# Start-up reordering with PE warm-up matmuls, chunk-0 square sums moved to VectorE, a one-transpose softmax reciprocal, and a split final store

A Trainium2 kernel in raw Bass, reviewed for correctness before it was run.

## The reference

~~~python
import math
import jax, jax.numpy as jnp
from jax import lax
import numpy as np
D_MODEL = 1024
BATCH = 1
SEQ = 256
DEPTH = 2
DEC_BATCH = 1
DEC_SEQ = 1024
PAST_LEN = 128
HEAD_DIM = 64
D_MIX = D_MODEL
D_DIL = 3 * D_MIX // 8
D_NA = D_MIX // 4
D_CONV = D_MIX - D_DIL - D_NA
N_DIL_HEADS = D_DIL // HEAD_DIM
N_NA_HEADS = D_NA // HEAD_DIM
D_IN = 3 * D_MIX
CONV_WIDTH = 3
DIL_BRANCHES = ((128, 1), (512, 4), (2048, 16))
DIL_BLOCK = 128
GRID_W = 64
NA_ROWS = 8
NA_COLS = 16
NA_COL_BLOCK = 16
NA_KEY_COLS = 32
ROPE_THETA = 10000.0
D_FF = -(-8 * D_MODEL // (3 * 256)) * 256
RMS_EPS = 1e-6
kernel_name = 'hybrid_bidir_conv_dilated_natten_encoder'
def rmsnorm(x, g):
    xf = x.astype(jnp.float32)
    y = xf * lax.rsqrt(jnp.mean(xf * xf, axis=-1, keepdims=True) + RMS_EPS)
    return (y * g.astype(jnp.float32)).astype(x.dtype)
def rope(x, pos):
    hd = x.shape[-1]
    inv = 1.0 / (ROPE_THETA ** (jnp.arange(0, hd, 2, dtype=jnp.float32) / hd))
    ang = pos[:, None] * inv[None, :]
    cos = jnp.cos(ang)[None, :, None, :]
    sin = jnp.sin(ang)[None, :, None, :]
    x1, x2 = jnp.split(x.astype(jnp.float32), 2, axis=-1)
    out = jnp.concatenate([x1 * cos - x2 * sin, x1 * sin + x2 * cos], axis=-1)
    return out.astype(x.dtype)
def masked_softmax(scores, mask):
    s = jnp.where(mask, scores, -jnp.inf)
    lse = jax.nn.logsumexp(s, axis=-1, keepdims=True)
    return jnp.exp(s - lse), lse[..., 0]
def dilated_branch(q, k, v, window, dilation):
    b, h, s, hd = q.shape
    half = window // (2 * dilation)
    L = s // dilation
    qb = math.gcd(L, DIL_BLOCK)
    nb = L // qb
    klen = qb + 2 * half
    def residues(t):
        return t.reshape(b, h, L, dilation, hd).swapaxes(2, 3)
    qr = residues(q).reshape(b, h, dilation, nb, qb, hd)
    pad = ((0, 0), (0, 0), (0, 0), (half, half), (0, 0))
    kp = jnp.pad(residues(k), pad)
    vp = jnp.pad(residues(v), pad)
    blk = np.arange(nb)
    kk = np.arange(klen)
    qq = np.arange(qb)
    idx = blk[:, None] * qb + kk[None, :]
    kw = kp[:, :, :, idx, :]
    vw = vp[:, :, :, idx, :]
    scores = jnp.einsum('bhrnqe,bhrnke->bhrnqk', qr, kw,
                        preferred_element_type=jnp.float32) * (hd ** -0.5)
    off = kk[None, :] - half - qq[:, None]
    key_pos = idx - half
    mask = (np.abs(off) <= half)[None] & ((key_pos >= 0) & (key_pos < L))[:, None, :]
    p, lse = masked_softmax(scores, mask)
    out = jnp.einsum('bhrnqk,bhrnke->bhrnqe', p.astype(v.dtype), vw,
                     preferred_element_type=jnp.float32)
    out = out.reshape(b, h, dilation, L, hd).swapaxes(2, 3).reshape(b, h, s, hd)
    lse = lse.reshape(b, h, dilation, L).swapaxes(2, 3).reshape(b, h, s)
    return out, lse
def dilated_attention(q, k, v):
    outs, lses = [], []
    for window, dilation in DIL_BRANCHES:
        o, l = dilated_branch(q, k, v, window, dilation)
        outs.append(o)
        lses.append(l)
    w = jax.nn.softmax(jnp.stack(lses, axis=0), axis=0)
    return jnp.einsum('gbhs,gbhse->bhse', w, jnp.stack(outs, axis=0))
def neighbourhood_attention(q, k, v, rpb):
    b, h, s, hd = q.shape
    rows = s // GRID_W
    wr = min(NA_ROWS, rows)
    ncb = GRID_W // NA_COL_BLOCK
    nk = wr * NA_KEY_COLS
    r = np.arange(rows)
    row_start = np.clip(r - wr // 2, 0, rows - wr)
    key_rows = row_start[:, None] + np.arange(wr)
    c0 = np.arange(ncb) * NA_COL_BLOCK
    kc0 = np.clip(c0 - NA_COLS // 2, 0, GRID_W - NA_KEY_COLS)
    key_cols = kc0[:, None] + np.arange(NA_KEY_COLS)
    key_idx = (key_rows[:, None, :, None] * GRID_W
               + key_cols[None, :, None, :]).reshape(rows, ncb, nk)
    kg = k[:, :, key_idx, :]
    vg = v[:, :, key_idx, :]
    qg = q.reshape(b, h, rows, ncb, NA_COL_BLOCK, hd)
    scores = jnp.einsum('bhrcqe,bhrcke->bhrcqk', qg, kg,
                        preferred_element_type=jnp.float32) * (hd ** -0.5)
    qc = c0[:, None] + np.arange(NA_COL_BLOCK)
    col_start = np.clip(qc - NA_COLS // 2, 0, GRID_W - NA_COLS)
    kcol = np.broadcast_to(key_cols[:, None, :], (ncb, wr, NA_KEY_COLS)).reshape(ncb, nk)
    col_ok = (kcol[:, None, :] >= col_start[:, :, None]) & (kcol[:, None, :] < col_start[:, :, None] + NA_COLS)
    drow = np.broadcast_to(key_rows[:, :, None] - r[:, None, None], (rows, wr, NA_KEY_COLS)).reshape(rows, nk)
    dcol = kcol[:, None, :] - qc[:, :, None]
    ri = drow + NA_ROWS - 1
    ci = np.clip(dcol + NA_COLS - 1, 0, 2 * NA_COLS - 2)
    bias = rpb[:, ri[:, None, None, :], ci[None, :, :, :]]
    scores = scores + bias[None].astype(jnp.float32)
    p, _ = masked_softmax(scores, col_ok)
    out = jnp.einsum('bhrcqk,bhrcke->bhrcqe', p.astype(v.dtype), vg,
                     preferred_element_type=jnp.float32)
    return out.reshape(b, h, s, hd)
def short_conv_mixer(gate_b, gate_c, h_in, conv_w):
    u = gate_c * h_in
    conv = lax.conv_general_dilated(
        u, conv_w[:, None, :].astype(u.dtype), window_strides=(1,),
        padding=((CONV_WIDTH // 2, CONV_WIDTH // 2),),
        dimension_numbers=('NWC', 'WIO', 'NWC'), feature_group_count=u.shape[-1])
    return gate_b * conv
def encoder_layer(x, g_pre_mix, w_in, conv_w, rpb, w_out, g_post_mix,
                  g_pre_ffn, w_gate, w_up, w_down, g_post_ffn):
    b, s, _ = x.shape
    hn = rmsnorm(x, g_pre_mix)
    proj = hn @ w_in
    sizes = [D_DIL] * 3 + [D_NA] * 3 + [D_CONV] * 3
    cuts = list(np.cumsum(sizes)[:-1])
    q_d, k_d, v_d, q_n, k_n, v_n, gate_b, gate_c, h_in = jnp.split(proj, cuts, axis=-1)
    pos = jnp.arange(s, dtype=jnp.float32)
    heads = lambda t, n: t.reshape(b, s, n, HEAD_DIM)
    to_bhsd = lambda t: t.transpose(0, 2, 1, 3)
    qd = to_bhsd(rope(heads(q_d, N_DIL_HEADS), pos))
    kd = to_bhsd(rope(heads(k_d, N_DIL_HEADS), pos))
    vd = to_bhsd(heads(v_d, N_DIL_HEADS))
    y_dil = dilated_attention(qd, kd, vd).astype(x.dtype)
    y_dil = y_dil.transpose(0, 2, 1, 3).reshape(b, s, D_DIL)
    qn = to_bhsd(heads(q_n, N_NA_HEADS))
    kn = to_bhsd(heads(k_n, N_NA_HEADS))
    vn = to_bhsd(heads(v_n, N_NA_HEADS))
    y_na = neighbourhood_attention(qn, kn, vn, rpb).astype(x.dtype)
    y_na = y_na.transpose(0, 2, 1, 3).reshape(b, s, D_NA)
    y_conv = short_conv_mixer(gate_b, gate_c, h_in, conv_w)
    mixed = jnp.concatenate([y_dil, y_na, y_conv], axis=-1) @ w_out
    x = x + rmsnorm(mixed, g_post_mix)
    hf = rmsnorm(x, g_pre_ffn)
    f = (jax.nn.silu(hf @ w_gate) * (hf @ w_up)) @ w_down
    return x + rmsnorm(f, g_post_ffn)
def setup_inputs(seed: int = 0) -> dict:
    key = jax.random.key(seed)
    ks = jax.random.split(key, 14)
    nrm = lambda k, shape, scale: jax.random.normal(k, shape, jnp.float32) * scale
    gain = lambda k: 1.0 + 0.05 * jax.random.normal(k, (DEPTH, D_MODEL), jnp.float32)
    return {
        'x_prompt': nrm(ks[0], (BATCH, SEQ, D_MODEL), 1.0),
        'x_sample': nrm(ks[1], (DEC_BATCH, DEC_SEQ, D_MODEL), 1.0),
        'g_pre_mix': gain(ks[2]),
        'w_in': nrm(ks[3], (DEPTH, D_MODEL, D_IN), D_MODEL ** -0.5),
        'conv_w': nrm(ks[4], (DEPTH, CONV_WIDTH, D_CONV), CONV_WIDTH ** -0.5),
        'rpb': nrm(ks[5], (DEPTH, N_NA_HEADS, 2 * NA_ROWS - 1, 2 * NA_COLS - 1), 0.2),
        'w_out': nrm(ks[6], (DEPTH, D_MIX, D_MODEL), D_MIX ** -0.5),
        'g_post_mix': gain(ks[7]),
        'g_pre_ffn': gain(ks[8]),
        'w_gate': nrm(ks[9], (DEPTH, D_MODEL, D_FF), D_MODEL ** -0.5),
        'w_up': nrm(ks[10], (DEPTH, D_MODEL, D_FF), D_MODEL ** -0.5),
        'w_down': nrm(ks[11], (DEPTH, D_FF, D_MODEL), D_FF ** -0.5),
        'g_post_ffn': gain(ks[12]),
    }
def reference(x_prompt, x_sample, g_pre_mix, w_in, conv_w, rpb, w_out, g_post_mix,
              g_pre_ffn, w_gate, w_up, w_down, g_post_ffn):
    y_prompt = x_prompt
    y_sample = x_sample
    for l in range(DEPTH):
        y_prompt = encoder_layer(y_prompt, g_pre_mix[l], w_in[l], conv_w[l], rpb[l], w_out[l],
                                 g_post_mix[l], g_pre_ffn[l], w_gate[l], w_up[l], w_down[l],
                                 g_post_ffn[l])
        y_sample = encoder_layer(y_sample, g_pre_mix[l], w_in[l], conv_w[l], rpb[l], w_out[l],
                                 g_post_mix[l], g_pre_ffn[l], w_gate[l], w_up[l], w_down[l],
                                 g_post_ffn[l])
    return (y_prompt, y_sample)
_drawn_inputs = setup_inputs
def setup_inputs(seed=0):
    import zlib
    import numpy as np
    out = dict(_drawn_inputs(seed))
    spreads = {}
    factors = {}
    for name, (base, spread) in spreads.items():
        noise = np.random.default_rng([zlib.crc32(name.encode()), seed]).standard_normal(out[name].shape)
        drawn = base * np.exp(spread * noise) if base else spread * noise
        out[name] = __import__('jax').numpy.asarray(drawn.astype(out[name].dtype))
    for name, factor in factors.items():
        out[name] = (out[name] * factor).astype(out[name].dtype)
    return out
~~~

## The kernel before

This version passed the check below.

Parts that the change does not touch are left out, as marked.

~~~python
from contextlib import ExitStack
import numpy as np
import concourse.bass as bass
from concourse import mybir
F32 = mybir.dt.float32
F32R = mybir.dt.float32r
ALU = mybir.AluOpType
ACT = mybir.ActivationFunctionType
P = 128
DEPTH = 2
D = 1024
KT = D // P
S_SAMPLE, S_PROMPT = 1024, 256
T = S_SAMPLE + S_PROMPT
CHUNKS = ((0, 512), (512, 512), (1024, 256))
NCH = len(CHUNKS)
TILES = T // P
HD = 64
D_DIL, D_NA, D_CONV = 384, 256, 384
D_IN = 3 * D
D_FF = 2816
FT = D_FF // P
GRID_W, NA_ROWS, NA_COLS = 64, 8, 16
EPS = 1e-6
SCRATCH = 256
MASKED = -1e30
SCALE = HD ** -0.5
TOP = 229247
DIL_UNITS = [(i, h, 0, 8) for i in range(8) for h in range(2)] + \
# ... lines 30 to 38 left out
NA_UNITS = [(i, h) + na_keys(i) for i in range(TILES) for h in range(2)]
NU = len(DIL_UNITS)
NP = NU // 2
BLOCKS = 5
DIL = (0, 1, 2)
LAST = 4
MIXED_ORDER = (0, 1, 2, 3, 5, 6, 7, LAST)
MIXED_PIECES = ((0, 2), (2, 4), (5, 7), (7, 8), (LAST, LAST + 1))
VBANKS = ((0, 0, 4), (1, 4, 4), (3, 8, 2))
FILL_BANK = 7
Y_BANK = 6
COVER_BANKS = (5, 4, FILL_BANK)
SUM_BANK = 7
CONV_AT = (1, 513, S_SAMPLE + 2)
STAGES = FT // 2
END = STAGES - 1
def quads(nkt):
    return [(a, min(4, nkt - a)) for a in range(0, nkt, 4)]
def units_of(b):
    return DIL_UNITS if b in DIL else NA_UNITS
def quad_starts(units):
    starts = [0]
    for u in units:
# ... lines 62 to 76 left out
COVER = (("c", 0), ("b", 0), ("h", 1), ("b", 1), ("c", 2))
FILL = ((("h", 0), ("k", 1), ("q", 1), ("v", 1)),
# ... lines 79 to 82 left out
FILL_FROM = (0, 0, 1, 1, 1)
FILL_WIDTH = ((2, 2, 1) * 4, (2, 2, 1) * 4, (2,) * 9, (2,) * 9, (3,) * 6)
# ... lines 85 to 99 left out
SLOT, WEIGHTS = {}, []
# ... lines 101 to 116 left out
NSLOT = 10
SPLIT_BESIDE = ({0: ("k", 1), 1: ("q", 1), 3: ("v", 1), 6: ("b", 0), 11: ("k", 2), 16: ("q", 2)},
# ... lines 119 to 122 left out
SPLIT = Numbered(WEIGHTS)
# ... lines 124 to 156 left out
GROUP = Numbered(groups())
GU = [g for g in GROUP if g[1] in "gu"]
GU_AT = {g: n for n, g in enumerate(GU)}
DN = [g for g in GROUP if g[1] == "d"]
DN_AT = {g: n for n, g in enumerate(DN)}
OUT = [g for g in GROUP if g[1] == "o"]
YO_DONE = Numbered(OUT)
ACC_DONE = Numbered(DN)
FC = [(L, f, c) for L, kind, f, c in GU if kind == "u"]
GATES = [(L, f, c) for L, kind, f, c in GU if kind == "g"]
GATE, SIG, SGR = Numbered(GATES), Numbered(GATES), Numbered(GATES)
HID, HID_HI, HID_LO = Numbered(FC), Numbered(FC), Numbered(FC)
# ... lines 169 to 175 left out
DRAIN = Numbered(drains())
ROPED = [g for g in DRAIN if g[1] in "kq" and g[2] in DIL]
SWAP, SINE, COSINE, ROPE = Numbered(ROPED), Numbered(ROPED), Numbered(ROPED), Numbered(ROPED)
CONVS = [(L, j, c) for L in range(DEPTH) for j in range(3) for c in range(NCH)]
SCALED_C, SCALED_Y = Numbered(CONVS), Numbered(CONVS)
SPLITS = [(L, p, b, c) for L in range(DEPTH) for b in range(BLOCKS) for c in range(NCH) for p in "kq"]
STACK_HI, STACK_LO = Numbered(SPLITS), Numbered(SPLITS)
EVENTS = [(-1, "x", c) for c in range(NCH)]
# ... lines 184 to 191 left out
SUMMED, MEANT, INVERTED, SPREAD, RSTD = (Numbered(EVENTS) for _ in range(5))
# ... lines 193 to 205 left out
HIGH_PACE = {1: (0, 0, 1, 2, 3, 2, 0, 0), 2: (0, 0, 0, 0, 1, 1, 1, 0)}
SQUARE_PACE = (0, 0, 0, 0, 0, 2, 3, 3)
# ... lines 208 to 213 left out
        order += eight(e, "y", 2) + eight(e, "x", 1) + eight(e, "x", 2)
        e += 1
        order += eight(e, "y", 0) + eight(e, "y", 1)
        if L + 1 < DEPTH:
            order += eight(e, "x", 0) + eight(e, "y", 2) + eight(e, "x", 1) + eight(e, "x", 2)
        else:
            order += eight(e, "y", 2)
    return order
SQUARE = Numbered(squares())
ON_VECTOR = [(-1, "x", 1)] + [(2 * L + 1, "x", 0) for L in range(DEPTH - 1)]
ADD = Numbered([q for q in SQUARE if q[3] and q[:3] not in ON_VECTOR])
ADD_V = Numbered([q for q in SQUARE if q[3] and q[:3] in ON_VECTOR])
Z_STEPS = [q for q in SQUARE if q[1] == "x" and q[0] >= 0]
Z_LAST = [(2 * DEPTH - 1, "x", c, k) for c in range(NCH) for k in range(KT)]
Z_HALF = Numbered(Z_STEPS + Z_LAST)
Z = Numbered(Z_STEPS + Z_LAST)
XHI = Numbered([q for q in SQUARE if q[1] == "x"])
XLO = Numbered([q for q in SQUARE if q[1] == "x"])
TP_BASE = [0]
for nb in range(DEPTH * BLOCKS):
    TP_BASE.append(TP_BASE[-1] + quad_starts(units_of(nb % BLOCKS))[-1])
MIXED = Numbered([(L, c, n) for L in range(DEPTH) for c in range(NCH) for n in range(len(MIXED_PIECES))])
def constants():
# ... lines 237 to 249 left out
    cmask = np.tile(np.where(ok, 0.0, MASKED).astype(f), (2, 1))
    eye_ones = np.concatenate([np.eye(P, dtype=f), np.ones((P, P), f)], 1)
    return np.ascontiguousarray(np.concatenate([cos128, sin128, log, cmask], 1)), eye_ones
def build(nc, xt, w_in, w_out, w_gate, w_up, w_down, gains, conv_w, rpb, tables, small, mixed,
          parked, out):
    with ExitStack() as ctx:
# ... lines 256 to 262 left out
        XH = [place(f"XH{c}", [P, KT, n], F32R) for c, (t0, n) in enumerate(CHUNKS)]
        x_at = at[0]
        XL = [place(f"XL{c}", [P, KT, n], F32R) for c, (t0, n) in enumerate(CHUNKS)]
        X = [place(f"X{c}", [P, KT, n], offset=x_at + KT * t0 * 4) for c, (t0, n) in enumerate(CHUNKS)]
        RS = place("RS", [P, T])
        w_at = at[0]
        at[0] += 5 * 8192
        EYE = place("EYE", [P, 2 * P])
        ident, ones = EYE[:, 0:P], EYE[:, P:2 * P]
        G = place("G", [P, DEPTH * 4 * KT])
        EPSC = place("EPSC", [P, 1])
        TINY = place("TINY", [P, 8])
        RQ, HALF = TINY[:, 0:4], TINY[:, 4:8]
        RI = place("RI", [P, 4])
# ... lines 277 to 279 left out
        WH = [place(f"WH{s}", [P, KT, P], F32R, offset=o) for s, o in enumerate(slots)]
        WL = [place(f"WL{s}", [P, KT, P], F32R, offset=o + 4096) for s, o in enumerate(slots)]
        RAW = [place(f"RAW{s}", [P, KT, P], offset=o + 4096) for s, o in enumerate(slots)]
        QH = place("QH", [P, T], F32R, offset=base)
        QL = place("QL", [P, T], F32R, offset=base + 5120)
        KH = place("KH", [P, T], F32R, offset=base + 10240)
        KL = place("KL", [P, T], F32R, offset=base + 15360)
        V = place("V", [P, TILES, 2, P], F32R, offset=base + 20480)
        YB = place("YB", [P, T], offset=base + 30720)
        TC = place("TC", [P, T + 4], offset=base + 35840)
        PR = place("PR", [P, 2, 1024], offset=base + 40992)
        pt = (w_at + 4 * 8192, base + 49184)
        PT = [place(f"PT{i}", [P, 2, 8, P], F32R, offset=o) for i, o in enumerate(pt)]
        RAW_OF = {part: place("R" + part, [P, T], offset=base + 57376 + 5120 * n)
                  for n, part in enumerate("kqv")}
        TA = place("TA", [P, T + 4], offset=base + 72736)
        SW = place("SW", [P, 512], offset=base + 77888)
        TAB = place("TAB", [P, 2 * T + 1920], offset=base + 79936)
        COS, SIN, LOG = TAB[:, 0:T], TAB[:, T:2 * T], TAB[:, 2 * T:]
        CMASK = place("CMASK", [P, GRID_W], offset=base + 82080)
        EB = place("EB", [P, 2, 14, GRID_W], offset=base + 82976)
        IB = place("IB", [P, 2, 10, GRID_W], offset=base + 90176)
        STAT = place("STAT", [P, 16], offset=base + 97856)
        NM, SM, RC, CW = STAT[:, 0:4], STAT[:, 4:8], STAT[:, 8:12], STAT[:, 12:15]
        YS = place("YS", [P, 2, P], offset=base + 97920)
        YO = [place(f"YO{c}", [P, KT, CHUNKS[c][1]], offset=base + o)
              for c, o in enumerate((0, 16384, 32768))]
        ACC = [place(f"ACC{c}", [P, KT, n], offset=base + KT * t0 * 4) for c, (t0, n) in enumerate(CHUNKS)]
        SQ = {k: place(f"SQ{k}", [P, 2, 512], offset=base + o) for k, o in (("y", 40992), ("x", 45088))}
        SS2 = place("SS2", [P, 256], offset=base + 81952)
        SS = {k: place(f"SS{k}", [P, 512], offset=base + o) for k, o in (("y", 49184), ("x", 51232))}
        RT = [place(f"RT{i}", [P, 512], offset=base + 53280 + 2048 * i) for i in range(2)]
        HH = [place(f"HH{t}", [P, T], F32R, offset=base + 57376 + 5120 * t) for t in range(2)]
        HL = [place(f"HL{t}", [P, T], F32R, offset=base + 67616 + 5120 * t) for t in range(2)]
        HF = [place(f"HF{t}", [P, T], offset=base + 67616 + 5120 * t) for t in range(2)]
        SG = place("SG", [P, T], offset=base + 77856)
        PS = ctx.enter_context(nc.psum_tensor("PS", [P, 8, 512], F32))
        def sem(name):
            return ctx.enter_context(nc.semaphore(name))
        s_small = sem("small")
        s_gains = sem("gains")
        s_eps = sem("eps")
        s_xin = [sem(f"xin{i}") for i in range(6)]
        s_res = [sem(f"res{c}") for c in range(NCH)]
        s_zst = [sem(f"zst{c}") for c in range(NCH)]
        s_load = [sem(f"load{s}") for s in range(NSLOT)]
        s_tab = sem("tab")
        s_log = sem("log")
        s_bias_in = sem("bias_in")
        s_cw = sem("cw")
        s_mload = [sem(f"mload{c}") for c in range(NCH)]
        s_yout = sem("yout")
# ... lines 332 to 393 left out
        def next_gain(e, k):
            return gcol(0, 0, k) if e < 0 else gcol((e + 1) // 2, 2 if e % 2 == 0 else 0, k)
        def stream(e):
            return ACC if e % 2 else YO
        def sums(e, kind, c):
# ... lines 399 to 408 left out
        def _(sp):
# ... lines 410 to 418 left out
            def load(unit):
# ... lines 420 to 423 left out
                sp.dma_start(RAW[s][:, :, :].rearrange("p t n -> p (t n)"),
                             views[kind][L, column(kind, i), :, :]).then_inc(s_load[s], 16)
            def chunk_of(flat, c):
                t0, n = CHUNKS[c]
                return flat[:, KT * t0:KT * (t0 + n)]
# ... lines 429 to 442 left out
            def residual(e, c):
                L = e // 2
                sp.wait_ge(s_group, GROUP[(L, "u", FT - 1, c) if e % 2 else (L, "o", KT - 1, c)])
                if e:
                    sp.wait_ge(s_zst[c], 16 * e)
                src = chunk_of(xt if e == 0 else parked[(e - 1) % 2], c)
                sp.dma_start(X[c][:, :, :].rearrange("p t n -> p (t n)"), src).then_inc(s_res[c], 16)
            def store(e, c):
                sp.wait_ge(s_z, Z[e, "x", c, KT - 1])
                dst = chunk_of(out if e == 2 * DEPTH - 1 else parked[e % 2], c)
                sp.dma_start(dst, stream(e)[c][:, :, :].rearrange("p t n -> p (t n)")) \
                    .then_inc(s_zst[c], 16)
            def taps(L, j):
                if L + j:
                    sp.wait_ge(s_tap, 3 * (3 * L + j))
                sp.dma_start(CW, conv_w[L, j, :, :]).then_inc(s_cw, 16)
            def biases(L, j):
                if j == 0:
                    sp.wait_ge(s_rope, ROPE[L, "q", 2, 2])
                    sp.dma_start(CMASK[:, :], tables[:, 2 * T + 1920:]).then_inc(s_bias_in, 16)
                else:
                    sp.wait_ge(s_masked, NU * (BLOCKS * L + 3 + j))
                for half in range(2):
                    rows = slice(1, 15) if half == 0 else slice(0, 14)
                    for h in range(2):
                        sp.dma_start(EB[64 * half:64 * half + 64, h, :, :], rpb[L, 2 * j + h, :, rows, :]) \
# ... lines 469 to 483 left out
            for L in range(DEPTH):
# ... lines 485 to 563 left out
                if L + 1 < DEPTH:
# ... lines 565 to 570 left out
                    load_tables(L + 1)
                    load((L + 1, "c", 0))
                    load((L + 1, "h", 0))
                    store(e, 1)
                    store(e, 2)
                else:
                    store(e, 0)
                    residual(e, 2)
                    store(e, 1)
                    store(e, 2)
            for c in range(NCH):
                sp.wait_ge(s_zst[c], 16 * 2 * DEPTH)
        @block.gpsimd
        def _(pool):
            def low(unit):
                s = SLOT[unit]
                pool.wait_ge(s_hi, SPLIT[unit])
                nc.gpsimd.tensor_tensor(WL[s][:, :, :], RAW[s][:, :, :], WH[s][:, :, :].bitcast(F32),
                                        ALU.subtract).then_inc(s_lo, 1)
            def add(e, kind, c, k):
                if k == 0:
# ... lines 592 to 619 left out
            def mixed_low(L, c, m):
                b0, b1 = MIXED_PIECES[m]
                pool.wait_ge(s_mhi, MIXED[L, c, m])
                src = YB[:, span(c)] if b0 == LAST else conv_out(c) if b1 == KT else X[c][:, b0:b1, :]
                dst, high_part = XL[c][:, b0:b1, :], XH[c][:, b0:b1, :]
                if b1 - b0 == 1:
                    dst, high_part = XL[c][:, b0, :], XH[c][:, b0, :]
                nc.gpsimd.tensor_tensor(dst, src, high_part.bitcast(F32), ALU.subtract).then_inc(s_mlo, 1)
            for part in "kqv":
                low((0, part, 0))
            nc.gpsimd.memset(HALF[:, :], -0.5).then_inc(s_half, 1)
            pool.wait_ge(s_half, 1)
            for c in range(NCH):
                for k in range(KT) if c != 1 else ():
                    add(-1, "x", c, k)
                invert(-1, "x", c)
            low((0, "c", 0))
            low((0, "h", 0))
            for L in range(DEPTH):
                for b in range(BLOCKS):
                    if b in (0, LAST):
                        scale_gate(L, b // 2)
                    for u in range(NU):
# ... lines 643 to 737 left out
        def _(act):
            def high(unit):
                s = SLOT[unit]
                act.wait_ge(s_load[s], LOADED[unit])
# ... lines 742 to 757 left out
            def mean(e, kind, c):
                act.wait_ge(s_sumd, SUMMED[e, kind, c])
                nj = CHUNKS[c][1] // P
                nc.scalar.activation(RQ[:, 0:nj], PS[:, SUM_BANK, 0:nj], ACT.Identity, scale=1.0 / D,
                                     bias=EPSC[:, 0:1]).then_inc(s_meant, MEANT.step((e, kind, c)))
            def keep(e, kind, c):
                n = CHUNKS[c][1]
                act.wait_ge(s_spread, SPREAD[e, kind, c])
                if kind == "y" and c == 2:
                    act.wait_ge(s_z, Z[e, "x", 0, KT - 1])
                dst = RT[c % 2][:, 0:n] if kind == "y" else RS[:, span(c)]
                nc.scalar.activation(dst, PS[:, SUM_BANK, 0:n], ACT.Copy) \
                    .then_inc(s_rstd, RSTD.step((e, kind, c)))
            def new_high(e, c, k):
                act.wait_ge(s_z, Z[e, "x", c, k])
                nc.scalar.activation(XH[c][:, k, :], stream(e)[c][:, k, :], ACT.Copy, scale=next_gain(e, k)) \
                    .then_inc(s_xh, XHI.step((e, "x", c, k)))
# ... lines 775 to 780 left out
            def split(L, part, b, c):
# ... lines 782 to 786 left out
                if part == "k" and c == 0:
                    if b:
                        act.wait_ge(s_scored, NU * (BLOCKS * L + b))
                    else:
                        act.wait_ge(s_xl, XLO[2 * L - 1, "x", 2, KT - 1])
                        for cc in range(NCH) if L else ():
                            act.wait_ge(s_zst[cc], 16 * 2 * L)
                dst = KH if part == "k" else QH
                nc.scalar.activation(dst[:, span(c)], RAW_OF[part][:, span(c)], ACT.Copy) \
                    .then_inc(s_stack_hi, STACK_HI.step(key))
            def split_v(nb):
                for g, (bank, a, n) in enumerate(VBANKS):
                    act.wait_ge(s_vt, 3 * nb + g + 1)
                    ps = PS[:, bank, 0:n * P].rearrange("p (t h d) -> p t h d", h=2, d=HD)
                    nc.scalar.activation(V[:, a:a + n, :, 0:HD], ps, ACT.Copy).then_inc(s_vh, 1)
            def attention(L, b, beside):
                nb = BLOCKS * L + b
                units, starts, tp = units_of(b), quad_starts(units_of(b)), TP_BASE[nb]
                first = NU * nb
                def exp(u):
                    i, h, k0, nkt = units[u]
                    act.wait_ge(s_masked, first + u + 1)
                    nc.scalar.activation(PR[:, u % 2, 0:nkt * P], PR[:, u % 2, 0:nkt * P], ACT.Exp,
                                         scale=-1.0, bias=NM[:, u % 4:u % 4 + 1],
                                         accum_out=SM[:, u % 4:u % 4 + 1]).then_inc(s_exped, 1)
                def across(pair):
                    act.wait_ge(s_pv, NP * nb + pair + 1)
                    ps = PS[HD:P, Y_BANK, :].rearrange("p (h m q) -> p h m q", h=2, m=2)
                    nc.scalar.activation(YS[0:HD, :, :], ps[:, :, 0, :], ACT.Copy).then_inc(s_across, 1)
                split_v(nb)
                exp(0)
                for u in range(NU):
                    if u and u % 2 == 0:
                        across(u // 2 - 1)
                    for g, (a, n) in enumerate(quads(units[u][3])):
                        act.wait_ge(s_tp, tp + starts[u] + g + 1)
                        nc.scalar.activation(
                            PT[u % 2][:, 0, a:a + n, :].rearrange("p t q -> p (t q)"),
                            PS[:, 4 + g, 0:n * P], ACT.Copy).then_inc(s_pth, 1)
                    if u + 1 < NU:
                        exp(u + 1)
                    beside(u)
                across(NP - 1)
            def store_block(L, b):
                act.wait_ge(s_yb, 2 * TILES * (BLOCKS * L + b + 1))
                act.dma_start(mixed[b, :, :], YB[:, :]).then_inc(s_yout, 16)
            def store_conv(L, j):
                act.wait_ge(s_drained, DRAIN[L, "b", j, 2])
# ... lines 835 to 858 left out
            def hidden_high(L, f, c):
                act.wait_ge(s_h, HID[L, f, c])
                nc.scalar.activation(HH[f % 2][:, span(c)], HF[f % 2][:, span(c)], ACT.Copy) \
                    .then_inc(s_hh, HID_HI.step((L, f, c)))
            def square_acc(L, c, k):
                act.wait_ge(s_acc, ACC_DONE[L, "d", END, c, k])
                square(ACC[c][:, k, :], 2 * L + 1, "y", c, k)
            act.wait_ge(s_eps, 1)
            act.wait_ge(s_gains, 16)
            high((0, "k", 0))
            for k in range(KT):
                first_high(0, k)
                if k in (3, 5):
                    high((0, "q" if k == 3 else "v", 0))
            for k in range(KT):
                first_high(1, k)
            for k in range(KT):
                square(ACC[0][:, k, :], -1, "x", 0, k)
            for k in range(KT):
                first_high(2, k)
            mean(-1, "x", 0)
            for k in range(3):
                square(ACC[1][:, k, :], -1, "x", 1, k)
            keep(-1, "x", 0)
            for k in range(3, KT):
                square(ACC[1][:, k, :], -1, "x", 1, k)
            mean(-1, "x", 1)
            high((0, "c", 0))
            for k in range(KT):
                square(ACC[2][:, k, :], -1, "x", 2, k)
            high((0, "h", 0))
            for L in range(DEPTH):
                e = 2 * L - 1
                keep(e, "x", 1)
                mean(e, "x", 2)
                keep(e, "x", 2)
                for c in range(2):
                    split(L, "k", 0, c)
                    split(L, "q", 0, c)
                for b in range(BLOCKS):
                    def more(u):
                        if (b, u) == (0, 2):
                            split(L, "k", 0, 2)
                            split(L, "q", 0, 2)
                        if u in SPLIT_BESIDE[b]:
                            high((L,) + SPLIT_BESIDE[b][u])
                        if (b, u) in ((1, 1), (3, 1)):
                            store_conv(L, b // 2)
# ... lines 907 to 1060 left out
        def _(dve):
            def add_square(e, kind, c, k):
                n = CHUNKS[c][1]
                dve.wait_ge(s_sq, SQUARE[e, kind, c, k])
# ... lines 1065 to 1068 left out
            def step(e, c, k):
                Y = stream(e)[c]
# ... lines 1071 to 1075 left out
                if k < KT:
# ... lines 1077 to 1079 left out
                    dve.wait_ge(s_zh, Z_HALF[key])
                    nc.vector.tensor_tensor(z, z, X[c][:, k, :], ALU.add).then_inc(s_z, Z.step(key))
                if k and e < 2 * DEPTH - 1:
                    key = (e, "x", c, k - 1)
                    dve.wait_ge(s_xh, XHI[key])
                    nc.vector.scalar_tensor_tensor(XL[c][:, k - 1, :], Y[:, k - 1, :], next_gain(e, k - 1),
                                                   XH[c][:, k - 1, :].bitcast(F32), ALU.mult,
                                                   ALU.subtract).then_inc(s_xl, XLO.step(key))
            def first_low(c):
                for k in range(KT):
                    key = (-1, "x", c, k)
# ... lines 1091 to 1161 left out
            def attention(L, b, table, beside, last_cover):
# ... lines 1163 to 1165 left out
                def mask(u):
# ... lines 1167 to 1173 left out
                    nc.vector.tensor_tensor_reduce(PR[:, u % 2, 0:nkt * P], ps[:, 0:nkt * P],
                                                   table(i, h, nkt), -1.0, 3e38, ALU.add, ALU.min,
                                                   NM[:, u % 4:u % 4 + 1]).then_inc(s_masked, 1)
                def add_parts(pair):
                    dve.wait_ge(s_across, NP * nb + pair + 1)
                    ps = PS[0:HD, Y_BANK, :].rearrange("p (h m q) -> p h m q", h=2, m=2)
                    nc.vector.tensor_tensor(YS[0:HD, :, :], ps[:, :, 1, :], YS[0:HD, :, :], ALU.add) \
                        .then_inc(s_summed, 1)
                    dve.wait_ge(s_summed, 2 * (NP * nb + pair) + 1)
                    nc.vector.tensor_tensor(YS[0:HD, :, :], ps[:, :, 0, :], YS[0:HD, :, :], ALU.add) \
                        .then_inc(s_summed, 1)
                def y(pair):
                    i = units[2 * pair][0]
                    if pair == 0 and b:
                        dve.wait_ge(s_yout, 16 * (4 * L + b))
                    dve.wait_ge(s_summed, 2 * (NP * nb + pair + 1))
                    dve.wait_ge(s_rb, NP * nb + pair + 1)
                    for h in range(2):
                        nc.vector.tensor_tensor(YB[HD * h:HD * h + HD, i * P:(i + 1) * P],
                                                PS[0:HD, Y_BANK, P * h:P * h + P], YS[0:HD, h, :],
                                                ALU.mult).then_inc(s_yb, 1)
                mask(0)
                mask(1)
                drain(*last_cover)
                for u in range(NU):
                    if u > 1 and u % 2:
                        y(u // 2 - 1)
                    for g, (a, n) in enumerate(quads(units[u][3])):
                        dve.wait_ge(s_pth, tp + starts[u] + g + 1)
                        high = PT[u % 2][:, 0, a:a + n, :].rearrange("p t q -> p (t q)")
                        nc.vector.tensor_tensor(
                            PT[u % 2][:, 1, a:a + n, :].rearrange("p t q -> p (t q)"),
                            PS[:, 4 + g, 0:n * P], high.bitcast(F32), ALU.subtract) \
                            .then_inc(s_ptl, 1)
                    if u and u % 2 == 0:
                        add_parts(u // 2 - 1)
                    if u + 2 < NU:
                        mask(u + 2)
                    if u % 2:
                        a = u % 4 - 1
                        dve.wait_ge(s_exped, first + u + 1)
                        nc.vector.reciprocal(RC[:, a:a + 2], SM[:, a:a + 2]).then_inc(s_recip, 1)
                    beside(u)
                add_parts(NP - 1)
                y(NP - 1)
            def dil_table(i, h, nkt):
                t = i if i < 8 else i - 8
                return LOG[:, 896 - P * t:896 - P * t + nkt * P]
            def na_table(i, h, nkt):
                if 2 <= i < 6:
                    return IB[:, h, :, :].rearrange("p r k -> p (r k)")
# ... lines 1225 to 1244 left out
            def hidden(L, f, c):
# ... lines 1246 to 1250 left out
                nc.vector.tensor_tensor(HL[f % 2][:, span(c)], HF[f % 2][:, span(c)],
                                        HH[f % 2][:, span(c)].bitcast(F32), ALU.subtract) \
                    .then_inc(s_hl, HID_LO.step((L, f, c)))
            def accumulate(L, s, c, k):
                key = (L, "d", s, c, k)
                if s == 0 and k == 0:
                    dve.wait_ge(s_zst[c], 16 * (2 * L + 1))
                dve.wait_ge(s_group, GROUP[key])
                ps = PS[:, bank_of(*key), 0:CHUNKS[c][1]]
                if s == 0:
                    ins = nc.vector.tensor_copy(ACC[c][:, k, :], ps)
                else:
                    ins = nc.vector.tensor_tensor(ACC[c][:, k, :], ACC[c][:, k, :], ps, ALU.add)
                ins.then_inc(s_acc, ACC_DONE.step(key))
            nc.vector.memset(EPSC[:, :], EPS).then_inc(s_eps, 1)
            dve.wait_ge(s_gains, 16)
            for c in range(NCH):
                first_low(c)
            for k in range(1, KT):
                add_square(-1, "x", 1, k)
            for L in range(DEPTH):
                for c in range(NCH):
                    for part in "kqv":
                        drain(L, part, 0, c)
                    if c < 2:
                        rope(L, "k", 0, c)
                        if c:
# ... lines 1278 to 1282 left out
                for b in range(BLOCKS):
# ... lines 1284 to 1292 left out
                    if b == 0:
                        dve.wait_ge(s_sq, SQUARE[2 * L - 1, "x", 2, KT - 1])
                        if L:
                            dve.wait_ge(s_zst[2], 16 * 2 * L)
                        for col in (0, S_SAMPLE + 1, T + 2):
                            nc.vector.memset(TC[:, col:col + 1], 0.0).then_inc(s_edge, 1)
# ... lines 1299 to 1414 left out
        def _(pe):
            def products(out, wh, wl, xh, xl, first, last):
                nc.tensor.matmul(out, wh, xh, start=first, stop=False)
                nc.tensor.matmul(out, wh, xl, start=False, stop=False)
                return nc.tensor.matmul(out, wl, xh, start=False, stop=last)
            def tiles(key, ts, order=tuple(range(KT))):
# ... lines 1421 to 1426 left out
                if t == KT - 1:
                    last.then_inc(s_group, GROUP.step(key))
            def drained(key):
                pe.wait_ge(s_drained, DRAIN[key])
            def gate_up_drained(L, kind, f, c):
                if kind == "g":
                    pe.wait_ge(s_gate, GATE[L, f, c])
                else:
                    pe.wait_ge(s_h, HID[L, f, c])
            def sum_squares(e, kind, c):
                pe.wait_ge(*added(KT - 1, e, kind, c))
                if SUMMED[e, kind, c] > 1:
                    pe.wait_ge(s_rstd, SUMMED[e, kind, c] - 1)
                for j in range(CHUNKS[c][1] // P):
                    last = nc.tensor.matmul(PS[:, SUM_BANK, j:j + 1], sums(e, kind, c)[:, j * P:(j + 1) * P],
                                            ones[:, 0:1], start=True, stop=True)
                last.then_inc(s_sumd, SUMMED.step((e, kind, c)))
            def spread(e, kind, c):
                pe.wait_ge(s_inverted, INVERTED[e, kind, c])
                for j in range(CHUNKS[c][1] // P):
                    last = nc.tensor.transpose(PS[:, SUM_BANK, j * P:(j + 1) * P],
                                               RI[:, j:j + 1].to_broadcast([P, P]), ident)
                last.then_inc(s_spread, SPREAD.step((e, kind, c)))
            def halves(key, event, order=tuple(range(KT))):
                tiles(key, range(4), order)
                if event:
                    spread(*event)
                tiles(key, range(4, KT), order)
            def first_projection(L, part, c, event=None):
                key = (L, part, 0, c)
                n = 3 * c + "kqv".index(part)
# ... lines 1458 to 1484 left out
            def turn_v(nb):
                for bank, a, n in VBANKS:
                    for j in range(n):
                        t = a + j
                        last = nc.tensor.transpose(PS[:, bank, j * P:(j + 1) * P],
                                                   RAW_OF["v"][:, t * P:(t + 1) * P], ident)
                    last.then_inc(s_vt, 1)
            def attention(L, b):
                nb = BLOCKS * L + b
                units, starts, tp = units_of(b), quad_starts(units_of(b)), TP_BASE[nb]
                first = NU * nb
                def scores(pair):
                    i, _, k0, nkt = units[2 * pair]
                    if pair:
                        pe.wait_ge(s_masked, first + 2 * pair)
                    if pair in (0, 4, 8):
                        pe.wait_ge(s_stack_lo, STACK_LO[(L, "k", b, 1) if pair == 0 else (L, "q", b, pair // 4)])
                    for a, n in quads(nkt):
                        keys = slice((k0 + a) * P, (k0 + a + n) * P)
                        for m, (q, k) in enumerate(((QH, KH), (QH, KL), (QL, KH))):
                            for h in range(2):
# ... lines 1506 to 1509 left out
                                if m == 2 and a + n == nkt:
                                    last.then_inc(s_scored, 1)
                def turn(u):
                    i, h, k0, nkt = units[u]
# ... lines 1514 to 1518 left out
                    for g, (a, n) in enumerate(quads(nkt)):
                        for j in range(n):
                            last = nc.tensor.transpose(
                                PS[:, 4 + g, j * P:(j + 1) * P],
                                PR[:, u % 2, (a + j) * P:(a + j + 1) * P], ident)
                        last.then_inc(s_tp, 1)
                def values(pair):
                    i, _, k0, nkt = units[2 * pair]
                    if nb + pair:
                        pe.wait_ge(s_yb, 2 * (NP * nb + pair))
                    pe.wait_ge(s_ptl, tp + starts[2 * pair + 2])
                    for h in range(2):
                        for a in range(nkt):
                            last = nc.tensor.matmul(PS[:, Y_BANK, 2 * P * h:2 * P * h + 2 * P],
                                                    V[:, k0 + a, h, :], PT[h][:, :, a, :],
                                                    start=a == 0, stop=a == nkt - 1)
                    last.then_inc(s_pv, 1)
                def spread_recip(pair):
                    pe.wait_ge(s_recip, NP * nb + pair + 1)
                    pe.wait_ge(s_summed, 2 * (NP * nb + pair + 1))
                    for h in range(2):
                        n = 2 * (pair % 2) + h
                        last = nc.tensor.transpose(PS[0:HD, Y_BANK, P * h:P * h + P],
                                                   RC[:, n:n + 1].to_broadcast([P, HD]), ident)
                    last.then_inc(s_rb, 1)
                steps, holder = fill_steps(L, b), (L,) + COVER[b] + (2,)
                def fill(u):
                    key, t0, t1 = steps[u]
                    if key is None:
                        return
                    if t0 == 0:
                        before = fill_groups(L, b).index(key)
                        drained(fill_groups(L, b)[before - 1] if before else holder)
                        pe.wait_ge(s_lo, SPLIT[key[:3]])
# ... lines 1553 to 1613 left out
            def down_groups(L, s, c, event=None):
# ... lines 1615 to 1617 left out
                for k in range(KT):
                    key = (L, "d", s, c, k)
                    at = DN_AT[key]
                    if k == 4 and event:
                        spread(*event)
                    if at % (STAGES * NCH * KT) >= 3:
                        pe.wait_ge(s_acc, ACC_DONE[DN[at - 3]])
                    for t in range(2):
                        w = SLOT[L, "d", 2 * s + t]
                        last = products(PS[:, bank_of(*key), 0:n], WH[w][:, k, :], WL[w][:, k, :],
                                        HH[t][:, t0:t0 + n], HL[t][:, t0:t0 + n], t == 0, t == 1)
                    last.then_inc(s_group, GROUP.step(key))
            first_projection(0, "k", 0)
            first_projection(0, "q", 0)
            pe.wait_ge(s_small, 16)
            for L in range(DEPTH):
                e = 2 * L - 1
                first_projection(L, "v", 0)
                sum_squares(e, *("y", 2) if L else ("x", 0))
                first_projection(L, "k", 1, (e, "y", 2) if L else (e, "x", 0))
                first_projection(L, "q", 1)
                if L:
                    first_projection(L, "v", 1)
                    sum_squares(e, "x", 1)
                    first_projection(L, "k", 2, (e, "x", 1))
                    first_projection(L, "q", 2)
                    sum_squares(e, "x", 2)
                    first_projection(L, "v", 2, (e, "x", 2))
                else:
                    sum_squares(e, "x", 1)
                    first_projection(L, "v", 1, (e, "x", 1))
                    sum_squares(e, "x", 2)
                    first_projection(L, "k", 2, (e, "x", 2))
                    first_projection(L, "q", 2)
                    first_projection(L, "v", 2)
                cover(L, 0, 0)
                for b in range(BLOCKS):
                    attention(L, b)
                output(L)
                e = 2 * L
# ... lines 1658 to 1706 left out
def kernel(x_prompt, x_sample, g_pre_mix, w_in, conv_w, rpb, w_out, g_post_mix,
# ... lines 1708 to 1729 left out
    args = [nc.dram_tensor(k, v.shape, F32, kind="ExternalInput").ap() for k, v in arrays.items()]
    mixed = nc.dram_tensor("mixed", [KT, P, T], F32, kind="Internal").ap()
    parked = [nc.dram_tensor(f"parked{i}", [P, KT * T], F32, kind="Internal").ap() for i in range(2)]
    out = nc.dram_tensor("out", [P, KT * T], F32, kind="ExternalOutput").ap()
# ... lines 1734 to 1740 left out
~~~

## The change

The change shortens the start and the tail of the kernel. Twenty zero matmuls warm the PE clock while the first data arrive, VectorE takes over the chunk-0 square sums from GpSimd, and the first two rms statistics are finished earlier in the projection order. In attention, the reciprocals of both heads are broadcast to 64 columns each, so one 128x128 transpose replaces two. The last output chunk is stored in four pieces as its rows become ready.

~~~diff
--- before.py
+++ after.py
@@ -48,8 +48,9 @@
 FILL_BANK = 7
 Y_BANK = 6
 COVER_BANKS = (5, 4, FILL_BANK)
 SUM_BANK = 7
+WARM = 20
 CONV_AT = (1, 513, S_SAMPLE + 2)
 STAGES = FT // 2
 END = STAGES - 1
 def quads(nkt):
@@ -219,9 +220,9 @@
         else:
             order += eight(e, "y", 2)
     return order
 SQUARE = Numbered(squares())
-ON_VECTOR = [(-1, "x", 1)] + [(2 * L + 1, "x", 0) for L in range(DEPTH - 1)]
+ON_VECTOR = [(-1, "x", 0), (-1, "x", 1)] + [(2 * L + 1, "x", 0) for L in range(DEPTH - 1)]
 ADD = Numbered([q for q in SQUARE if q[3] and q[:3] not in ON_VECTOR])
 ADD_V = Numbered([q for q in SQUARE if q[3] and q[:3] in ON_VECTOR])
 Z_STEPS = [q for q in SQUARE if q[1] == "x" and q[0] >= 0]
 Z_LAST = [(2 * DEPTH - 1, "x", c, k) for c in range(NCH) for k in range(KT)]
@@ -299,10 +300,11 @@
         CMASK = place("CMASK", [P, GRID_W], offset=base + 82080)
         EB = place("EB", [P, 2, 14, GRID_W], offset=base + 82976)
         IB = place("IB", [P, 2, 10, GRID_W], offset=base + 90176)
         STAT = place("STAT", [P, 16], offset=base + 97856)
-        NM, SM, RC, CW = STAT[:, 0:4], STAT[:, 4:8], STAT[:, 8:12], STAT[:, 12:15]
+        NM, SM, CW = STAT[:, 0:4], STAT[:, 4:8], STAT[:, 12:15]
         YS = place("YS", [P, 2, P], offset=base + 97920)
+        RC = place("RC", [P, 2, HD], offset=base + 98944)
         YO = [place(f"YO{c}", [P, KT, CHUNKS[c][1]], offset=base + o)
               for c, o in enumerate((0, 16384, 32768))]
         ACC = [place(f"ACC{c}", [P, KT, n], offset=base + KT * t0 * 4) for c, (t0, n) in enumerate(CHUNKS)]
         SQ = {k: place(f"SQ{k}", [P, 2, 512], offset=base + o) for k, o in (("y", 40992), ("x", 45088))}
@@ -318,8 +320,10 @@
             return ctx.enter_context(nc.semaphore(name))
         s_small = sem("small")
         s_gains = sem("gains")
         s_eps = sem("eps")
+        s_warm0 = sem("warm0")
+        s_warm = sem("warm")
         s_xin = [sem(f"xin{i}") for i in range(6)]
         s_res = [sem(f"res{c}") for c in range(NCH)]
         s_zst = [sem(f"zst{c}") for c in range(NCH)]
         s_load = [sem(f"load{s}") for s in range(NSLOT)]
@@ -451,8 +455,15 @@
                 sp.wait_ge(s_z, Z[e, "x", c, KT - 1])
                 dst = chunk_of(out if e == 2 * DEPTH - 1 else parked[e % 2], c)
                 sp.dma_start(dst, stream(e)[c][:, :, :].rearrange("p t n -> p (t n)")) \
                     .then_inc(s_zst[c], 16)
+            def store_last(e, c):
+                n = CHUNKS[c][1]
+                for k in range(0, KT, 2):
+                    sp.wait_ge(s_z, Z[e, "x", c, k + 1])
+                    sp.dma_start(chunk_of(out, c)[:, k * n:(k + 2) * n],
+                                 stream(e)[c][:, k:k + 2, :].rearrange("p t n -> p (t n)")) \
+                        .then_inc(s_zst[c], 16)
             def taps(L, j):
                 if L + j:
                     sp.wait_ge(s_tap, 3 * (3 * L + j))
                 sp.dma_start(CW, conv_w[L, j, :, :]).then_inc(s_cw, 16)
@@ -576,11 +587,11 @@
                 else:
                     store(e, 0)
                     residual(e, 2)
                     store(e, 1)
-                    store(e, 2)
+                    store_last(e, 2)
             for c in range(NCH):
-                sp.wait_ge(s_zst[c], 16 * 2 * DEPTH)
+                sp.wait_ge(s_zst[c], 16 * (2 * DEPTH + (KT // 2 - 1 if c == 2 else 0)))
         @block.gpsimd
         def _(pool):
             def low(unit):
                 s = SLOT[unit]
@@ -629,9 +640,9 @@
                 low((0, part, 0))
             nc.gpsimd.memset(HALF[:, :], -0.5).then_inc(s_half, 1)
             pool.wait_ge(s_half, 1)
             for c in range(NCH):
-                for k in range(KT) if c != 1 else ():
+                for k in range(KT) if c == 2 else ():
                     add(-1, "x", c, k)
                 invert(-1, "x", c)
             low((0, "c", 0))
             low((0, "h", 0))
@@ -867,10 +878,10 @@
             act.wait_ge(s_gains, 16)
             high((0, "k", 0))
             for k in range(KT):
                 first_high(0, k)
-                if k in (3, 5):
-                    high((0, "q" if k == 3 else "v", 0))
+                if k in (5, 7):
+                    high((0, "q" if k == 5 else "v", 0))
             for k in range(KT):
                 first_high(1, k)
             for k in range(KT):
                 square(ACC[0][:, k, :], -1, "x", 0, k)
@@ -882,15 +893,17 @@
             keep(-1, "x", 0)
             for k in range(3, KT):
                 square(ACC[1][:, k, :], -1, "x", 1, k)
             mean(-1, "x", 1)
+            keep(-1, "x", 1)
             high((0, "c", 0))
             for k in range(KT):
                 square(ACC[2][:, k, :], -1, "x", 2, k)
             high((0, "h", 0))
             for L in range(DEPTH):
                 e = 2 * L - 1
-                keep(e, "x", 1)
+                if L:
+                    keep(e, "x", 1)
                 mean(e, "x", 2)
                 keep(e, "x", 2)
                 for c in range(2):
                     split(L, "k", 0, c)
@@ -1188,10 +1201,10 @@
                         dve.wait_ge(s_yout, 16 * (4 * L + b))
                     dve.wait_ge(s_summed, 2 * (NP * nb + pair + 1))
                     dve.wait_ge(s_rb, NP * nb + pair + 1)
                     for h in range(2):
-                        nc.vector.tensor_tensor(YB[HD * h:HD * h + HD, i * P:(i + 1) * P],
-                                                PS[0:HD, Y_BANK, P * h:P * h + P], YS[0:HD, h, :],
+                        own = slice(HD * h, HD * h + HD)
+                        nc.vector.tensor_tensor(YB[own, i * P:(i + 1) * P], PS[own, Y_BANK, 0:P], YS[0:HD, h, :],
                                                 ALU.mult).then_inc(s_yb, 1)
                 mask(0)
                 mask(1)
                 drain(*last_cover)
@@ -1211,9 +1224,10 @@
                         mask(u + 2)
                     if u % 2:
                         a = u % 4 - 1
                         dve.wait_ge(s_exped, first + u + 1)
-                        nc.vector.reciprocal(RC[:, a:a + 2], SM[:, a:a + 2]).then_inc(s_recip, 1)
+                        nc.vector.reciprocal(RC[:, :, :], SM[:, a:a + 2].unsqueeze(2).to_broadcast([P, 2, HD])) \
+                            .then_inc(s_recip, 1)
                     beside(u)
                 add_parts(NP - 1)
                 y(NP - 1)
             def dil_table(i, h, nkt):
@@ -1261,12 +1275,18 @@
                     ins = nc.vector.tensor_copy(ACC[c][:, k, :], ps)
                 else:
                     ins = nc.vector.tensor_tensor(ACC[c][:, k, :], ACC[c][:, k, :], ps, ALU.add)
                 ins.then_inc(s_acc, ACC_DONE.step(key))
+            nc.vector.memset(HF[1][:, 0:512], 0.0).then_inc(s_warm0, 1)
+            dve.wait_ge(s_warm0, 1)
+            nc.vector.tensor_copy(HH[0][:, 0:512], HF[1][:, 0:512]).then_inc(s_warm, 1)
             nc.vector.memset(EPSC[:, :], EPS).then_inc(s_eps, 1)
             dve.wait_ge(s_gains, 16)
-            for c in range(NCH):
-                first_low(c)
+            first_low(0)
+            first_low(1)
+            for k in range(1, KT):
+                add_square(-1, "x", 0, k)
+            first_low(2)
             for k in range(1, KT):
                 add_square(-1, "x", 1, k)
             for L in range(DEPTH):
                 for c in range(NCH):
@@ -1535,13 +1555,10 @@
                     last.then_inc(s_pv, 1)
                 def spread_recip(pair):
                     pe.wait_ge(s_recip, NP * nb + pair + 1)
                     pe.wait_ge(s_summed, 2 * (NP * nb + pair + 1))
-                    for h in range(2):
-                        n = 2 * (pair % 2) + h
-                        last = nc.tensor.transpose(PS[0:HD, Y_BANK, P * h:P * h + P],
-                                                   RC[:, n:n + 1].to_broadcast([P, HD]), ident)
-                    last.then_inc(s_rb, 1)
+                    nc.tensor.transpose(PS[:, Y_BANK, 0:P], RC[:, :, :].rearrange("p h d -> p (h d)"), ident) \
+                        .then_inc(s_rb, 1)
                 steps, holder = fill_steps(L, b), (L,) + COVER[b] + (2,)
                 def fill(u):
                     key, t0, t1 = steps[u]
                     if key is None:
@@ -1626,27 +1643,34 @@
                         w = SLOT[L, "d", 2 * s + t]
                         last = products(PS[:, bank_of(*key), 0:n], WH[w][:, k, :], WL[w][:, k, :],
                                         HH[t][:, t0:t0 + n], HL[t][:, t0:t0 + n], t == 0, t == 1)
                     last.then_inc(s_group, GROUP.step(key))
+            pe.wait_ge(s_warm, 1)
+            for _ in range(WARM):
+                nc.tensor.matmul(PS[:, FILL_BANK, :], HH[0][:, 0:P], HH[0][:, 0:512], start=True, stop=True)
             first_projection(0, "k", 0)
             first_projection(0, "q", 0)
             pe.wait_ge(s_small, 16)
             for L in range(DEPTH):
                 e = 2 * L - 1
-                first_projection(L, "v", 0)
-                sum_squares(e, *("y", 2) if L else ("x", 0))
-                first_projection(L, "k", 1, (e, "y", 2) if L else (e, "x", 0))
-                first_projection(L, "q", 1)
                 if L:
+                    first_projection(L, "v", 0)
+                    sum_squares(e, "y", 2)
+                    first_projection(L, "k", 1, (e, "y", 2))
+                    first_projection(L, "q", 1)
                     first_projection(L, "v", 1)
                     sum_squares(e, "x", 1)
                     first_projection(L, "k", 2, (e, "x", 1))
                     first_projection(L, "q", 2)
                     sum_squares(e, "x", 2)
                     first_projection(L, "v", 2, (e, "x", 2))
                 else:
+                    sum_squares(e, "x", 0)
+                    first_projection(L, "v", 0, (e, "x", 0))
+                    first_projection(L, "k", 1)
                     sum_squares(e, "x", 1)
-                    first_projection(L, "v", 1, (e, "x", 1))
+                    first_projection(L, "q", 1, (e, "x", 1))
+                    first_projection(L, "v", 1)
                     sum_squares(e, "x", 2)
                     first_projection(L, "k", 2, (e, "x", 2))
                     first_projection(L, "q", 2)
                     first_projection(L, "v", 2)
~~~

## The check

The check is the build for the chip, then a run in the instruction-level simulator with its race detector on. The run must end, and the outputs must be finite and agree with the reference within bounds. The ways it can end:

A. it passes
B. a data race: two accesses to the same memory (SBUF, PSUM or DRAM) that nothing orders, a PSUM bank conflict among them
C. a semaphore race: a wait that different increments can meet, or an increment or clear that is not ordered with a wait and can change what the wait sees
D. deadlock or hang: instructions wait on each other for ever, whether the build finds the cycle, the simulator stops, or the run times out
E. NaN or inf turns up in an output or on the way
F. wrong values: finite, but they differ from the reference by more than the check allows
G. a read of memory that was never written or still holds another tile's data, or an access out of bounds
H. the build refuses the kernel: no space, an operand or instruction that the hardware rules do not allow, or a check of the builder such as low-precision accumulation
I. the chip stops the program with an error

## The review, before the run

**Single-buffered RC (first suspicion).** `RC` used to hold two pairs and now holds one.
- VectorE rewrites it for pair p+1 at u = 2p+3. In that same trip `y(u // 2 - 1)` runs first and waits `s_rb >= NP * nb + pair + 1`, which PE raises from the transpose that reads `RC`.
- Across blocks, the closing `y(NP - 1)` gives the same order.
- `s_recip` still rises once per pair, and the column choice a = 0 or 2 matches `SM`'s u % 4.

**Y_BANK.** The transpose now writes all 128 partitions of columns 0:128, so it also overwrites rows 64:128, which ScalarE's `across` reads.
- PE waits `s_summed >= 2 * (NP * nb + pair + 1)`. `add_parts` waited `s_across` before those increments, so the ScalarE read is over.
- The next `values` waits `s_yb`, two increments per pair as before.
- Layout: `RC[q, h*64+d]` turns into row h*64+d, column q. `PS[own, Y_BANK, 0:P]` is therefore 1/sum of head h.
- For h=1 the inputs start at PSUM partition 64 and SBUF partition 0. The Trainium skill's VectorE page restricts start partitions between two SBUF inputs; here only one input is in SBUF.

**Placement of RC.** `YS` ends at base+98944 and `RC` ends at base+99456.
- The visible allocations before base sum to 129280 bytes plus three tiny tensors. With 32-byte padding and a start of 256, base is about 129632.
- The end is then about 229088, under `TOP = 229247`. `place` and the start offset are hidden.
- A weight slot that shares this tail would also cover `YS`. `RC`'s last read precedes `YS`'s last read.

**Warm-up.**
- `HF[1]` and `HH[0]` alias `TA` and `RAW_OF["k"]`. Nothing visible uses those bytes at the start: x lands in ACC, below base+40960, and the tables start at base+79936.
- Memset to copy is ordered by `s_warm0`, and copy to PE by `s_warm`. The copy writes F32R, so the matmul operands have a rounding producer.
- The first drain into `RAW_OF["k"]` waits for a group that PE issues after the warm matmuls.
- Bank 7 is written only by PE until `sum_squares`, which overwrites with `start=True`.

**Square sums.** `ON_VECTOR` feeds both numberings. `ADD_V` runs (-1,x,0), then (-1,x,1), as VectorE executes them, and GpSimd now starts with chunk 2.
- ScalarE's chunk-0 squares come after `first_high(1, k)`, which is what VectorE's `first_low(1)` needs before its adds. There is no cycle.
- `SS["x"]` is rewritten for chunk 1 only after `mean(-1, "x", 0)`, hence after PE read it.

**Event order, layer 0.**
- PE runs sum(x,0), spread inside v0, k1, sum(x,1), spread inside q1, v1, sum(x,2), spread inside k2.
- sum(x,1) needs `s_rstd >= 1`. `keep(-1, "x", 0)` follows only three chunk-1 squares and the spread in v0.
- `keep(-1, "x", 1)` needs the spread in q1, which needs `mean(-1, "x", 1)` and GpSimd's invert. Both come earlier in their streams.
- sum(x,2) needs two keeps and the chunk-2 adds, which follow `keep(-1, "x", 1)` on ScalarE. `RSTD` keeps its order and `if L:` avoids a duplicate.
- Projection, group and drain orders are unchanged. Every spread moves earlier or stays, so bank reuse that waits on drains cannot newly block.
- Moving `high` for q and v later delays GpSimd but keeps the `SPLIT` order.

**Final store.** Chunk 2 receives three earlier stores plus four pieces: 7 x 16 = 112. The wait is 16 x (4 + 3) = 112. Each piece waits for `Z` of its second row, and no later instruction writes its rows of ACC[2]. The earlier waits on `s_zst[2]` ask for at most 48 and precede these stores.

**Numerics.** The reciprocal values and the multiplication are the same as before, and the warm products are never read.

**Least trust.** The hidden body of `first_projection` must honour `event` for (v,0) and (q,1), which never carried one before. The hidden bound in `place` comes next, then the mixed PSUM/SBUF start partitions in `y`.

Chances: A 0.80, B 0.03, C 0.01, D 0.05, E 0.01, F 0.02, G 0.01, H 0.06, I 0.01.

Forecast: A

## The result

The version passed the check. It also gave the right result on a Trainium2 chip.

## Which parts matter

Each of these was run through the same check:

- the change without its part at lines 1215 to 1543 (from `nc.vector.reciprocal(RC[:, a:a + 2], SM[:, a:a + 2]).then_inc(s_recip,`) of the kernel before: was refused by the build ("AssertionError: ((-1, 'x', 1, 1), 8, 1) /   line 1073, in build: @block.vector /   line 1283, in _: add_square(-1, "x", 1, k)")
- the change without its part at lines 1630 to 1648 (from `first_projection(0, "k", 0)`) of the kernel before: passed the check

## Why

**The numbering of the square sums.** `ON_VECTOR` now lists `(-1, "x", 0)` and `(-1, "x", 1)`, so `ADD_V` gives the chunk-0 sums, k = 1 to 7, the numbers 1 to 7. The first chunk-1 sum is number 8. VectorE must therefore issue the chunk-0 adds first, and the new code does.

The run without lines 1215 to 1543 bears on this point. It kept the new list but put back the old VectorE start, which issues no chunk-0 adds and so begins with the chunk-1 adds, and the build refused it with `((-1, 'x', 1, 1), 8, 1)`, raised from `add_square(-1, "x", 1, k)`. The tuple fits number 8 being issued as step 1.

**The place of `first_low(2)`.** On ScalarE the chunk-0 squares come before `first_high(2, k)`. On VectorE the chunk-0 adds now come before `first_low(2)`. `SQ` holds two slots per kind. Leaving all three `first_low` calls in front of the adds could make VectorE wait for chunk-2 high parts while ScalarE waits for a free `SQ` slot. The wait inside `square` is left out above, and this slip was not run.

**One `RC` instead of two.** In trip u = 2p+3, `y(u // 2 - 1)` is `y(p)` and waits `s_rb` for pair p. The reciprocal of pair p+1 comes later in the same trip. PE has thus read `RC` before it is rewritten, and `y(NP - 1)` gives the same order between blocks. A reciprocal issued before that wait would overwrite values PE may still read (not run).

**The wider transpose.** It now covers rows 64 to 127 of `Y_BANK`, which ScalarE reads in `across`. PE waits `s_summed` for both sums of the pair, and the first sum waited `s_across`, so that read has ended. Row 64h+d of the result holds the reciprocal of head h, which is what `PS[own, Y_BANK, 0:P]` reads. Had `y` kept its old operand for h = 1, `PS[0:HD, Y_BANK, P * h:P * h + P]`, it would have read what `values` left at columns 128 to 255 and given wrong values (not run).

**The warm-up.** `s_warm0` orders the memset before the copy, and `s_warm` orders the copy before PE. The run without lines 1630 to 1648 has no warm matmuls and PE's old layer-0 order, and it passes. The other changes, ScalarE's earlier `keep(-1, "x", 1)` among them, therefore passed the check under either PE order. The warm matmuls and the new PE order are not needed for the result.

**The final store.** Chunk 2 gets three whole stores and four pieces, 7 x 16 = 112, and the last wait asks for 16 x (4 + 3) = 112. The old bound of 64 could be met while pieces were still in flight (not run). Because 112 is the full sum, it can be met only when every piece has landed. The Trainium skill's page on DMA, on counting by 16, warns against lower shared counts.

**Not settled.** The refused run stopped at the first mismatch on VectorE, so it says nothing of the reciprocal, `RC` or `spread_recip` taken alone. No run shows a time, so whether any part makes the kernel faster is open. The bodies of `square`, `place` and `first_projection` are left out above, and the pass speaks for them only as a whole.

## On a chip

The version also gave the right result on a Trainium2 chip, so correctness there is shown for that run. What the check leaves open is the purpose of the warm-up: the Trainium skill's TensorE page says the PE clock rises only after sustained activity in a free-running window, and nothing shown measures whether `WARM = 20` achieves that.

## The review in hindsight

The forecast was right. Two steps carried it. One was closing the single `RC` through the `s_rb` wait that `y` makes before the next reciprocal. The other was the check that `ADD_V` runs chunk 0 and then chunk 1 "as VectorE executes them". The refused leave-out run, which had no chunk-0 adds on VectorE, confirms that chunk 1 is numbered from 8 and that the kernel's own assertion in `step` guards this numbering during the build.

One step was thin. The claim that there is no cycle was argued only from `first_low(1)`. The tighter point is that `first_low(2)` moved behind the chunk-0 adds, which matters if `square` waits for a free `SQ` slot (its wait is left out above), because ScalarE issues `first_high(2, k)` after the chunk-0 squares. The diff shows that move and the review does not discuss it.

The place named as least trusted, `first_projection` with events at (v, 0) and (q, 1), held. The hidden bound in `place` held as well, since the build accepted it.

## What to carry to other kernels

When work moves from one engine to another, check that the receiving engine issues it in the order its semaphore numbering assumes; here a list changed without the matching adds on VectorE was refused by the build. When a completion wait covers several transfers on one semaphore, recount the total after splitting any of them. A leave-out run that passes shows only that the part is not needed for the result, and says nothing of its speed.
